# A change to a kernel

A Trainium2 kernel in raw Bass. Each change is traced through the code before it is run; then its result is given, and at the end why.

## The inputs

From the reference program:

~~~python
D_MODEL = 1024
BATCH = 1
SEQ = 256
DEPTH = 1
D_CONV = D_MODEL // 2
CONV_WIDTH = 31
N_RNN_HEADS = 4
RNN_HEAD_DIM = 128
D_RNN = N_RNN_HEADS * RNN_HEAD_DIM
RNN_CHUNK = 64
N_ATT_HEADS = 8
D_LATENT = 128
ATT_HEAD_DIM = 64
D_ATT = N_ATT_HEADS * ATT_HEAD_DIM
N_IDX_HEADS = 4
IDX_HEAD_DIM = 64
TOPK_MAX = 256
Q_BLOCK = 128
N_BUCKETS = 32
MAX_EXACT = N_BUCKETS // 2
MAX_DISTANCE = 128
N_EXPERTS = 32
TOPK_EXPERTS = 4
D_EXPERT = 256
D_SHARED = 256
ROUTE_SCALE = 2.5
MOE_BLOCK = 128
N_BRANCH = 3
DEEPNORM_ALPHA = (2 * DEPTH) ** 0.25
DEEPNORM_BETA = (8 * DEPTH) ** -0.25
LN_EPS = 1e-5
SPLITS = (2 * D_CONV,
          D_RNN, D_RNN, D_RNN, D_RNN,
          N_ATT_HEADS * D_LATENT, D_LATENT,
          N_IDX_HEADS * IDX_HEAD_DIM, IDX_HEAD_DIM, N_IDX_HEADS,
          N_BRANCH * D_MODEL)
N_IN = sum(SPLITS)
kernel_name = "hybrid_conv_hgrn2_dsa_moe_deepnorm"
_drawn_inputs = setup_inputs
def setup_inputs(seed: int = 0) -> dict:
    key = jax.random.key(seed)
    ks = jax.random.split(key, 32)
    f32 = jnp.float32
    def nrm(k, shape, scale):
        return jax.random.normal(k, shape, f32) * scale
    L, D, B = DEPTH, D_MODEL, DEEPNORM_BETA
    return {
        "x": nrm(ks[0], (BATCH, SEQ, D), 1.0),
        "ln_in_g": 1.0 + nrm(ks[1], (D,), 0.05),
        "ln_in_b": nrm(ks[2], (D,), 0.02),
        "w_in": nrm(ks[3], (L, D, N_IN), D ** -0.5),
        "b_in": nrm(ks[4], (L, N_IN), 0.02),
        "conv_dw": nrm(ks[5], (L, CONV_WIDTH, D_CONV), CONV_WIDTH ** -0.5),
        "conv_b": nrm(ks[6], (L, D_CONV), 0.02),
        "conv_ln_g": 1.0 + nrm(ks[7], (L, D_CONV), 0.05),
        "conv_ln_b": nrm(ks[8], (L, D_CONV), 0.02),
        "w_conv_proj": nrm(ks[9], (L, D_CONV, D), B * D_CONV ** -0.5),
        "hgrn_gamma": nrm(ks[10], (L, D_RNN), 0.5),
        "hgrn_norm_g": 1.0 + nrm(ks[11], (L, D_RNN), 0.05),
        "w_rnn_proj": nrm(ks[12], (L, D_RNN, D), B * D_RNN ** -0.5),
        "kv_norm_g": 1.0 + nrm(ks[13], (L, D_LATENT), 0.05),
        "w_uv": nrm(ks[14], (L, N_ATT_HEADS, D_LATENT, ATT_HEAD_DIM), B * D_LATENT ** -0.5),
        "w_att_proj": nrm(ks[15], (L, D_ATT, D), B * D_ATT ** -0.5),
        "rel_bias": nrm(ks[16], (N_BUCKETS, N_ATT_HEADS), 0.5),
        "w_out": nrm(ks[17], (L, D, D), B * D ** -0.5),
        "ln_mix_g": 1.0 + nrm(ks[18], (L, D), 0.05),
        "ln_mix_b": nrm(ks[19], (L, D), 0.02),
        "router_w": nrm(ks[20], (L, D, N_EXPERTS), D ** -0.5),
        "router_b": nrm(ks[21], (L, N_EXPERTS), 0.01),
        "w_expert_gu": nrm(ks[22], (L, N_EXPERTS, D, 2 * D_EXPERT), D ** -0.5),
        "w_expert_dn": nrm(ks[23], (L, N_EXPERTS, D_EXPERT, D), B * D_EXPERT ** -0.5),
        "w_shared_gu": nrm(ks[24], (L, D, 2 * D_SHARED), D ** -0.5),
        "w_shared_dn": nrm(ks[25], (L, D_SHARED, D), B * D_SHARED ** -0.5),
        "ln_ffn_g": 1.0 + nrm(ks[26], (L, D), 0.05),
        "ln_ffn_b": nrm(ks[27], (L, D), 0.02),
    }
def setup_inputs(seed=0):
    import zlib
    import numpy as np
    out = dict(_drawn_inputs(seed))
    spreads = {}
    factors = {'conv_b': 2.786,
     'conv_ln_b': 5.554,
     'hgrn_norm_g': 3.3,
     'kv_norm_g': 8.0,
     'ln_ffn_b': 3.12}
    for name, (base, spread) in spreads.items():
        noise = np.random.default_rng([zlib.crc32(name.encode()), seed]).standard_normal(out[name].shape)
        drawn = base * np.exp(spread * noise) if base else spread * noise
        out[name] = __import__('jax').numpy.asarray(drawn.astype(out[name].dtype))
    for name, factor in factors.items():
        out[name] = (out[name] * factor).astype(out[name].dtype)
    return out
~~~

## The kernel

This version passes the check below. Parts that the changes do not touch are left out, as marked.

~~~python
import math
from contextlib import ExitStack
import concourse.bass as bass
from concourse import mybir
F32 = mybir.dt.float32
I32 = mybir.dt.int32
U8 = mybir.dt.uint8
ALU = mybir.AluOpType
ACT = mybir.ActivationFunctionType
AX = mybir.AxisListType
P = 128
D = 1024
SEQ = 256
TB = SEQ // P
KD = D // P
# ... lines 16 to 19 left out
NH_A = 8
# ... lines 21 to 25 left out
NE = 32
# ... lines 27 to 29 left out
ALPHA = 2.0 ** 0.25
EPS = 1e-5
CAP = 64
NPAIR = NE // 2
# ... lines 34 to 43 left out
HALVES = [1, 2, 4, 8, 16, 32, 64]
def build(nc, x, ln_in_g, ln_in_b, w_in, b_in, conv_dw, conv_b, conv_ln_g, conv_ln_b, w_conv_proj,
# ... lines 46 to 51 left out
    with ctx:
        def sb(name, shape, dt=F32):
            return ctx.enter_context(nc.sbuf_tensor(name, shape, dt))
        def sem(name):
            return ctx.enter_context(nc.semaphore(name))
        ring = sb("ring", [P, WSLOTS * SLOT])
        h = sb("h", [P, TB, D])
        hT = sb("hT", [P, KD, SEQ])
        consts = sb("consts", [P, 7, P])
# ... lines 61 to 63 left out
        mv = sb("mv", [P, 4, 2])
        rstd = sb("rstd", [P, 4])
        small = sb("small", [P, 72])
        ident, ones, before, can, never, mean_w, mean_o = (consts[:, i, :] for i in range(7))
# ... lines 68 to 74 left out
        gb = gb_conv[:, 0:2 * D].rearrange("p (a d) -> p a d", a=2)
# ... lines 76 to 129 left out
        xT = mpart("late", KD, 2 * CAP)
# ... lines 131 to 133 left out
        rw = mpart("early", KD, NE)
        slot_of = [mpart("early", TB, 2 * CAP) for _ in range(3)]
        slot_gate = [mpart("early", TB, 2 * CAP) for _ in range(3)]
        hid = mpart("early", F_E)
# ... lines 138 to 143 stand in the diff
        rank_in = mpart("biases", TB, NE)
        top8 = mpart("biases", TB, 8)
        wsum = mpart("biases", TB)
        rb = mpart("biases", NE)
        cmax = mpart("biases", 1)
        iota_c = mpart("late", CAP)
        g_over = mpart("early", TB, NE)
        count = sb("count", [1, 1], I32)
# ... lines 152 to 161 stand in the diff
        s_turn = sem("turn_done")
        s_free = [sem("bank0_free"), sem("bank1_free")]
        s_sig = sem("sigmoid_ready")
# ... lines 165 to 181 left out
        s_on = sem("rnn_o_in_psum"); s_osq = sem("rnn_o_squares_ready"); s_ms = sem("rnn_ms_ready")
        s_rdg = sem("rnn_rstd_diagonal"); s_rsp = sem("rnn_rstd_spread")
# ... lines 184 to 191 stand in the diff
        s_sl = sem("expert_silu_ready"); s_hid = sem("expert_hidden_ready"); s_htp = sem("hidden_and_gates_in_psum")
        s_hg = sem("hidden_and_gates_ready"); s_dn = sem("expert_down_ready"); s_yo = sem("expert_out_ready")
        s_add = sem("expert_out_added"); s_Sf = sem("slots_found"); s_acc = sem("residual_ready")
# ... lines 195 to 201 left out
        stream = [(strip(w_in2, COL_IDX, N_IDX_COLS), KD, N_IDX_COLS)]
        free_at = [3]
        for c0, last in ((0, 7), (512, 7), (COL_AQ, 9), (COL_AQ + 512, 11), (COL_RF, 13), (COL_RQ, 15),
                         (COL_RI, 17), (COL_RG, 19)):
            stream.append((strip(w_in2, c0), KD, 512))
            free_at.append(last)
        BRANCH = [(2, w_att_proj), (0, w_conv_proj), (1, w_rnn_proj)]
        T_BR = [19, 27, 35]
        for (g, w), t0 in zip(BRANCH, T_BR):
            stream.append((w[0].rearrange("(k p) n -> p k n", p=P), 4, D))
            free_at.append(t0 + 8)
            for half in range(2):
                stream.append((strip(w_in2, COL_GATE + g * D + half * 512), KD, 512))
                free_at.append(t0 + 4 * half + 4)
        I_BR = [9, 12, 15]
        I_OUT = 18
        T_OUT = 43
        for half in range(2):
            stream.append((strip(w_out[0], half * 512), KD, 512))
            free_at.append(T_OUT + 3 + half)
        I_SGU, I_SDN = 20, 21
        stream.append((strip(w_shared_gu[0], 0), KD, 512))
        stream.append((w_shared_dn[0].rearrange("(k p) n -> p k n", p=P), 2, D))
        T_SH = T_OUT + 4
        free_at += [T_SH + 2, None]
        assert len(stream) == 22
        def slot(n, k, w):
            s = n % WSLOTS
            return ring[:, s * SLOT:s * SLOT + k * w].rearrange("p (k n) -> p k n", k=k)
        def arrived(eng, n):
            eng.wait_ge(s_w[n % WSLOTS], 16 * (n // WSLOTS + 1))
# ... lines 233 to 263 left out
            if not (isinstance(i, int) and i == 0):
                eng.wait_ge(s, value)
        block = ctx.enter_context(nc.Block())
# ... lines 267 to 273 stand in the diff
                sp.dma_start(prow[r:r + 4, :], a[0].rearrange("(m p) -> m p", p=P)).then_inc(s_par, 16)
            sp.dma_start(prow[76:78, :], b_in[0, COL_IDX + 128:COL_IDX + 384].rearrange("(m p) -> m p", p=P)).then_inc(s_par, 16)
            for z in range(2):
                sp.dma_start(prow[78:79, 64 * z:64 * z + 64],
                             b_in[0, COL_IDX + 384:COL_IDX + 448].rearrange("(m p) -> m p", p=64)).then_inc(s_par, 16)
            def load_item(i, q, j):
                s, _ = pair_item(0, q, j)
                if j < 2:
                    sp.dma_start(wslot(s).rearrange("p (k n) -> p k n", k=KD),
                                 gu_d[i * 6 + (2 * q + j)]).then_inc(s_w[s], 16)
                else:
                    sp.dma_start(wslot(s).rearrange("p (e f n) -> p e f n", e=2, f=2),
                                 dn_d[bass.ds(i * 6 + 2 * q, 2)].rearrange("e p f n -> p e f n")).then_inc(s_w[s], 16)
            def load_pair(i, q):
                for j in range(3):
                    sp.wait_ge(s_dn if j == 2 else s_gu, i * 3 + (q - 2))
                    load_item(i, q, j)
            for n, (src, k, w) in enumerate(stream):
                if n == 16:
                    sp.wait_ge(s_on, 1)
                    load_item(0, 0, 0)
                if n == 18:
                    sp.wait_ge(s_ot, 1)
                    load_item(0, 0, 2)
                if n >= WSLOTS:
                    sp.wait_ge(s_turn, free_at[n - WSLOTS])
                sp.dma_start(slot(n, k, w), src).then_inc(s_w[n % WSLOTS], 16)
            sp.wait_ge(s_turn, T_OUT)
            load_item(0, 0, 1)
            for q in range(1, 3):
                for j in range(3):
                    n = 16 + 3 * (q - 1) + j
                    if n < 21:
                        sp.wait_ge(s_turn, free_at[n])
                    else:
                        sp.wait_ge(s_sdn, 1)
# ... lines 310 to 314 left out
            with sp.If(over(sp)):
                sp.wait_ge(s_dn, NPAIR)
                def load(e):
                    after_first(sp, o_dn, e, e)
                    sp.dma_start(wslot(0).rearrange("p (k n) -> p k n", k=KD), gu_d[e]).then_inc(o_w, 16)
                    sp.dma_start(wslot(1)[:, 0:2 * D].rearrange("p (f n) -> p f n", f=2), dn_d[e]).then_inc(o_w, 16)
# ... lines 321 to 323 left out
            for b in range(TB):
                sp.wait_ge(s_y, b + 1)
                sp.dma_start(out[0, b * P:(b + 1) * P, :], h[:, b, :]).then_inc(s_out, 16)
            sp.wait_ge(s_out, 16 * TB)
        @block.gpsimd
        def _(pool_e):
# ... lines 330 to 332 left out
            def power(t):
                powers[0] += 1
                pool_e.wait_ge(s_pin, powers[0])
                pool_e.tensor_tensor(t, t, minus_half.to_broadcast((P, t.shape[1])), ALU.pow).then_inc(s_pout, 1)
            pool_e.dma_start(dw_rows[0:TAPS, :], conv_dw[0]).then_inc(s_rp, 16)
            pool_e.dma_start(relb[0:NBUCKET, :], rel_bias).then_inc(s_rp, 16)
            pool_e.dma_start(buckets[0:NBUCKET, :], c_onehot).then_inc(s_rp, 16)
            pool_e.dma_start(row_bias[:, 0:128], rows(b_in[0, COL_IDX:COL_IDX + 128], 128)).then_inc(s_rp, 16)
            pool_e.dma_start(row_bias[:, 128:132], rows(b_in[0, COL_GATE - 4:COL_GATE], 4)).then_inc(s_rp, 16)
            pool_e.dma_start(ri_bias, rows(b_in[0, COL_RI:COL_RI + 512], 512)).then_inc(s_rp, 16)
            pool_e.dma_start(kvg, rows(kv_norm_g[0], 128)).then_inc(s_rp, 16)
# ... lines 344 to 360 left out
            pool_e.dma_start(rw, router_w[0].rearrange("(k p) e -> p k e", p=P)).then_inc(s_ro, 16)
            pool_e.dma_start(rb, rows(router_b[0], NE)).then_inc(s_ro, 16)
            pool_e.wait_ge(s_turn, T_BR[1] + KD)
            for i, a in enumerate((ln_mix_g, ln_mix_b)):
                pool_e.dma_start(gb[:, i, :], rows(a[0], D)).then_inc(s_gb2, 16)
# ... lines 366 to 368 left out
            for b in range(TB):
                power(rstd[:, b:b + 1])
            pool_e.wait_ge(s_h2, TB)
            for i, a in enumerate((ln_ffn_g, ln_ffn_b)):
                pool_e.dma_start(gb[:, i, :], rows(a[0], D)).then_inc(s_gb3, 16)
            for b in range(TB):
                power(rstd[:, b:b + 1])
        @block.scalar
        def _(act):
            q = [0]
            def link(ins):
# ... lines 380 to 395 stand in the diff
            act.wait_ge(s_lbv, 2)
            nc.scalar.activation(lb_a, lb_a, ACT.Ln)
            link(nc.scalar.activation(lb_ln, lb, ACT.Ln, bias=1.0, scale=-1.0))
            act.sem_inc(s_lba, 1)
            def evac(t, outs, sem_out):
                act.wait_ge(s_turn, t + 1)
                for n, (dst, bias) in enumerate(outs):
                    ins = nc.scalar.activation(dst, banks(t % 2)[:, n * SEQ:(n + 1) * SEQ], ACT.Identity, bias=bias)
                    ins.then_inc(sem_out, 1)
                done[sem_out] = done.get(sem_out, 0) + len(outs)
                act.wait_ge(sem_out, done[sem_out])
                act.sem_inc(s_free[t % 2], 1)
            done = {}
            evac(1, [(qiT[:, 0, :], col(B_QI)), (qiT[:, 1, :], col(B_QI + 1))], s_qk)
            evac(2, [(kiT, col(B_KI))], s_qk)
            def conv_gate(c):
                t = 3 + c
                act.wait_ge(s_turn, t + 1)
                if c >= 2:
                    act.wait_ge(s_u, c - 1)
                nc.scalar.activation(gate_tmp[:, c % 2, :], banks(t % 2)[:, SEQ:2 * SEQ], ACT.Sigmoid,
# ... lines 417 to 419 left out
            nc.scalar.copy(cT, banks(5)[:, 0:SEQ]).then_inc(s_cT, 1)
# ... lines 421 to 458 left out
            for n, bk in enumerate((2, 6, 2)):
                act.wait_ge(s_pTp, n + 1)
                nc.scalar.copy(probsT[:, n].rearrange("p h t -> p (h t)"), banks(bk, 2)).then_inc(s_pT, 1)
# ... lines 462 to 467 left out
            for i in range(2):
                t = 17 + i
                act.wait_ge(s_turn, t + 1)
# ... lines 471 to 477 left out
            nc.scalar.copy(aT.rearrange("p c t -> p (c t)"), banks(6, 2)).then_inc(s_aT, 1)
            def branch_gate(br, m):
                t = T_BR[br] + m
                n = 8 * br + m
                act.wait_ge(s_turn, t + 1)
# ... lines 483 to 486 left out
                nc.scalar.activation(gate_tmp[:, n % 2, :], banks(t % 2)[:, 0:SEQ], ACT.Tanh, scale=0.5,
# ... lines 488 to 493 left out
            for m in range(KD):
# ... lines 495 to 497 left out
                if m == 6:
                    act.wait_ge(s_cn, 1)
                    for c in range(4):
                        ins = nc.scalar.activation(conv[:, c, :], conv[:, c, :], ACT.Silu, bias=col(B_CLB + c), scale=col(B_CG + c))
                    ins.then_inc(s_cT2, 1)
            for m in range(KD):
                branch_gate(1, m)
                if m == 0:
                    act.wait_ge(s_on, 1)
# ... lines 507 to 518 stand in the diff
            act.sem_inc(s_free[T_SH % 2], 1)
            act.wait_ge(s_xp, 1)
            nc.scalar.copy(xT.rearrange("p k s -> p (k s)"), banks(0, 2)).then_inc(s_xc, 1)
            def pair(i, q, last=False):
# ... lines 523 to 526 left out
                nc.scalar.activation(silu_e, banks(2)[:, 0:F_E], ACT.Silu).then_inc(s_sl, 1)
                if not last:
                    act.wait_ge(s_xp, p + 2)
                    nc.scalar.copy(xT.rearrange("p k s -> p (k s)"), banks(0, 2)).then_inc(s_xc, 1)
                act.wait_ge(s_htp, p + 1)
                if not (isinstance(p, int) and p < 3):
                    act.wait_ge(s_add, p - 2)
                nc.scalar.copy(hg[q], banks(3)).then_inc(s_hg, 1)
            for q in range(3):
                pair(0, q)
            with act.Fori(1, NPAIR // 3) as i:
                for q in range(3):
                    pair(i, q)
            pair(NPAIR // 3, 0, last=True)
            with act.If(over(act)):
# ... lines 542 to 546 left out
                with act.Fori(1, NE) as e:
                    over_silu(e)
        @block.vector
        def _(dve):
# ... lines 551 to 554 left out
                ins.then_inc(q_v, 1)
            def sync():
                dve.wait_ge(q_v, q[0])
# ... lines 558 to 587 stand in the diff
            dve.sem_inc(s_lbv, 1)
            dve.wait_ge(s_lba, 1)
            link(V.reciprocal(lb_ln, lb))
            link(V.tensor_tensor(lb, lb, lb_ln, ALU.mult))
            link(V.tensor_tensor(lb, lb, lb, ALU.subtract))
# ... lines 593 to 596 left out
            link(V.tensor_tensor(lb_a, lb_a, lb, ALU.add))
            dve.wait_ge(s_turn, 1)
            dve.wait_ge(s_rp, 16 * 7)
            for b in range(TB):
                step(V.tensor_tensor(c_tok_major[:, b, :], banks(0)[:, 256 * b:256 * b + 128], row_bias[:, 0:128], ALU.add))
                step(V.tensor_tensor(wi[:, b, :], banks(0)[:, 256 * b + 128:256 * b + 132], row_bias[:, 128:132], ALU.add))
# ... lines 603 to 608 left out
            link(V.tensor_reduce(ssq, cum[:, 0:256].rearrange("p (b c) -> p b c", b=TB), AX.X, ALU.add))
            rsqrt(crs, ssq, 1.0 / P)
# ... lines 611 to 613 left out
            def conv_in(c):
                t = 3 + c
                dve.wait_ge(s_sig, c + 1)
                V.scalar_tensor_tensor(u_pad[:, c, TAPS - 1:UW], banks(t % 2)[:, 0:SEQ], col(c),
                                       gate_tmp[:, c % 2, :], ALU.add, ALU.mult).then_inc(s_u, 1)
# ... lines 619 to 646 left out
            def conv_taps(first, end):
                sync()
                since = q[0]
                for k in range(first, end):
                    for c in range(4):
                        src = u_pad[:, c, k:k + SEQ]
# ... lines 653 to 664 left out
            for b, (lg, w, bk) in enumerate(((logits0, P, 2), (logits1, SEQ, 4))):
                dve.wait_ge(s_lg, b + 1)
                nb = w // P
                src = banks(bk, 2 * nb).rearrange("p (h s) -> p h s", h=NH_A)
# ... lines 669 to 681 left out
            V.tensor_tensor(cum, ls, fz, ALU.subtract).then_inc(s_hp, 1)
# ... lines 683 to 697 left out
            for b in range(TB):
                t = 15 + b
                dve.wait_ge(s_turn, t + 1)
                V.tensor_tensor(v_tok[:, b, :], banks(t % 2), ri_bias, ALU.add).then_inc(s_rv, 1)
# ... lines 702 to 706 left out
            def level_diff(lv):
                d = (fz, ls)[lv % 2]
                if lv < 7:
                    half = HALVES[lv]
# ... lines 711 to 736 left out
            def merge(br, m):
# ... lines 738 to 741 left out
                if br == 0:
                    V.scalar_tensor_tensor(merged[:, m, :], gate_tmp[:, n % 2, :], 1.0, y, ALU.add, ALU.mult).then_inc(s_mg, 1)
                    dve.wait_ge(s_mg, n + 1)
                    dve.sem_inc(s_free[t % 2], 1)
                else:
                    link(V.scalar_tensor_tensor(gate_tmp[:, n % 2, :], gate_tmp[:, n % 2, :], 1.0, y, ALU.add, ALU.mult))
                    dve.sem_inc(s_free[t % 2], 1)
                    V.tensor_tensor(merged[:, m, :], merged[:, m, :], gate_tmp[:, n % 2, :], ALU.add).then_inc(s_mg, 1)
# ... lines 750 to 760 left out
            for m in range(KD):
# ... lines 762 to 766 left out
                if m == 1:
                    dve.wait_ge(s_mean, 1)
                    V.tensor_tensor(conv, conv, over_blocks(banks(7)[:, 0:SEQ]), ALU.subtract).then_inc(s_cen, 1)
# ... lines 770 to 780 left out
            for m in range(KD):
                merge(1, m)
                if m == 2:
                    dve.wait_ge(s_ms, 1)
                    rsqrt(rrs, banks(2)[:, 0:8])
# ... lines 786 to 795 left out
            for m in range(KD):
                merge(2, m)
            for b in range(TB):
                for half in range(2):
                    n = 2 * b + half
                    t = T_OUT + n
                    dve.wait_ge(s_turn, t + 1)
                    hh = h[:, b, half * 512:(half + 1) * 512]
                    V.scalar_tensor_tensor(hh, hh, 2 * ALPHA, banks(t % 2), ALU.mult, ALU.add).then_inc(s_rs, 1)
# ... lines 805 to 818 stand in the diff
            sync()
            link(V.memset(top8[:, :, TOPE:8], -BANNED))
            for b in range(TB):
# ... lines 822 to 825 left out
            link(V.tensor_tensor(gate, scores, sel, ALU.mult))
            link(V.tensor_reduce(wsum, gate, AX.X, ALU.add))
            link(V.reciprocal(wsum, wsum))
            link(V.scalar_tensor_tensor(gate, gate, ROUTE_SCALE, wsum.rearrange("p (b o) -> p b o", o=1).to_broadcast((P, TB, NE)),
                                        ALU.mult, ALU.mult))
            link(V.tensor_scalar(rank_in, sel, -1000.0, 1000.0, ALU.mult, ALU.add))
            dve.wait_ge(s_rk, 1)
            link(V.tensor_tensor(rank_in, rank_in, banks(3)[:, 0:2 * NE].rearrange("p (b e) -> p b e", b=TB), ALU.add))
# ... lines 834 to 846 left out
            link(V.tensor_reduce(cmax[0:1, :], banks(3)[0:1, 64:64 + NE], AX.X, ALU.max))
            V.tensor_copy(count[:, :], cmax[0:1, :]).then_inc(s_cnt, 1)
            dve.wait_ge(s_ssl, 1)
            dve.wait_ge(s_turn, T_SH + 2)
            V.tensor_tensor(hid_s.rearrange("p f t -> p (f t)"), silu_s.rearrange("p f t -> p (f t)"), banks((T_SH + 1) % 2),
# ... lines 852 to 854 left out
            def pair(i, q_, last=False):
                p = i * 3 + q_
                if not last:
# ... lines 858 to 863 left out
                V.tensor_tensor(hid, silu_e, banks(2)[:, F_E:2 * F_E], ALU.mult).then_inc(s_hid, 1)
                dve.wait_ge(s_dn, p + 1)
                if not (isinstance(p, int) and p == 0):
                    dve.wait_ge(s_add, p)
# ... lines 868 to 870 left out
            with dve.Fori(1, NPAIR // 3) as i:
                for q_ in range(3):
# ... lines 873 to 882 stand in the diff
                                    ALU.mult).then_inc(o_h, 1)
                    dve.wait_ge(o_dn, e + 1)
                    for b in range(TB):
# ... lines 886 to 892 stand in the diff
        @block.tensor
        def _(pe):
            T = nc.tensor
            turns_on = [0, 0]
            def start_turn(t):
# ... lines 898 to 912 stand in the diff
                return ins
            def tokm(dst, w, c0, n, b, src=hT, nk=KD):
                for k in range(nk):
                    ins = T.matmul(dst, src[:, k, b * P:(b + 1) * P], w[:, k, c0:c0 + n], start=(k == 0), stop=(k == nk - 1))
                return ins
            pe.wait_ge(s_par, 16 * 10)
            pe.wait_ge(s_rp, 16 * 7)
            pe.wait_ge(s_con, 16)
            T.transpose(banks(6)[:, 0:79], prow[0:79, :], consts[0:79, 0, 0:79])
# ... lines 922 to 933 stand in the diff
            start_turn(1)
# ... lines 935 to 942 stand in the diff
                t = 3 + c
                start_turn(t)
                feat(banks(t % 2)[:, 0:SEQ], slot(1, KD, 512), c * P)
                feat(banks(t % 2)[:, SEQ:2 * SEQ], slot(2, KD, 512), c * P).then_inc(s_turn, 1)
                if c == 0:
                    pe.wait_ge(s_cr, 2)
                    for b in range(TB):
                        ins = T.transpose(banks(5)[:, b * P:(b + 1) * P], c_tok_major[:, b, :], ident)
                    ins.then_inc(s_cTp, 1)
                if c == 1:
                    pe.wait_ge(s_qk, 3)
                    pe.wait_ge(s_cT, 1)
                    for b in range(TB):
                        w = (b + 1) * P
                        for hh in range(NH_I):
                            lo = 64 * (hh % 2)
                            ins = T.matmul(banks(2 + 2 * b + hh % 2)[:, hh // 2 * w:(hh // 2 + 1) * w],
                                           qiT[lo:lo + 64, hh // 2, b * P:(b + 1) * P], kiT[lo:lo + 64, 0:w],
                                           start=True, stop=True)
                        ins.then_inc(s_sc, 1)
            def two_blocks(t, item, c0):
                arrived(pe, item)
                start_turn(t)
                w = slot(item, KD, 512)
                feat(banks(t % 2)[:, 0:SEQ], w, c0)
                feat(banks(t % 2)[:, SEQ:2 * SEQ], w, c0 + P).then_inc(s_turn, 1)
# ... lines 969 to 991 left out
            for b in range(TB):
# ... lines 993 to 995 left out
                tokm(banks(t % 2), slot(7, KD, 512), 0, 512, b).then_inc(s_turn, 1)
# ... lines 997 to 1014 left out
            for hh in range(NH_A):
                lo = 64 * (hh % 2)
# ... lines 1017 to 1039 left out
            def branch(br, m, src):
# ... lines 1041 to 1048 left out
                feat(banks(t % 2)[:, SEQ:2 * SEQ], slot(item, 4, D), m * P, src=src, nk=4).then_inc(s_turn, 1)
# ... lines 1050 to 1052 left out
            for m in range(KD):
# ... lines 1054 to 1067 left out
                if m == 4:
                    pe.wait_ge(s_cdg, 1)
                    T.matmul(banks(7)[:, SEQ:2 * SEQ], ones, cvs[:, 0:SEQ], start=True, stop=True).then_inc(s_csp, 1)
# ... lines 1071 to 1073 left out
            for hh in range(NH_R):
                o = banks(6, 2)[:, hh * SEQ:(hh + 1) * SEQ]
                T.matmul(o[:, 0:P], v_tok[:, 0, hh * P:(hh + 1) * P], inner[:, hh, 0, :], start=True, stop=True)
                T.matmul(o[:, P:SEQ], v_tok[:, 0, hh * P:(hh + 1) * P], inter[:, hh, :], start=True, stop=False)
                ins = T.matmul(o[:, P:SEQ], v_tok[:, 1, hh * P:(hh + 1) * P], inner[:, hh, 1, :], start=False, stop=True)
            ins.then_inc(s_on, 1)
            pe.wait_ge(s_cT2, 1)
            for m in range(KD):
                branch(1, m, conv)
                if m == 1:
                    pe.wait_ge(s_osq, 1)
                    for n in range(8):
                        ins = T.matmul(banks(2)[:, n:n + 1], fz[:, n * P:(n + 1) * P], mean_o[:, 0:1], start=True, stop=True)
                    ins.then_inc(s_ms, 1)
                if m == 3:
                    pe.wait_ge(s_rdg, 1)
                    for z in range(2):
                        ins = T.matmul(banks(4 + z), ones, ls[:, 512 * z:512 * z + 512], start=True, stop=True)
                    ins.then_inc(s_rsp, 1)
            pe.wait_ge(s_ot, 1)
            for m in range(KD):
                branch(2, m, oT_rnn)
            pe.wait_ge(s_mg, 24)
            for b in range(TB):
                for half in range(2):
                    t = T_OUT + 2 * b + half
# ... lines 1100 to 1122 stand in the diff
            T.matmul(banks(3)[:, NE:2 * NE], before, sel[:, 1, :], start=False, stop=True)
# ... lines 1124 to 1130 stand in the diff
                        ins = T.matmul(banks(0, 2)[:, k * P:(k + 1) * P], h[:, b, k * P:(k + 1) * P], slot_of[q][:, b, :],
                                       start=(b == 0), stop=(b == 1))
                ins.then_inc(s_xp, 1)
            def add_out(q, last=False):
                for b in range(TB):
# ... lines 1136 to 1143 stand in the diff
                p = i * 3 + q
                first = isinstance(p, int) and p == 0
                for e in range(2):
# ... lines 1147 to 1151 left out
                for k in range(KD):
                    for e in range(2):
                        w = wslot(PAIR_SLOTS[q][e]).rearrange("p (k n) -> p k n", k=KD)
                        ins = T.matmul(banks(2)[e * CAP:(e + 1) * CAP, :], xT[:, k, e * CAP:(e + 1) * CAP], w[:, k, :],
                                       start=(k == 0), stop=(k == KD - 1))
                ins.then_inc(s_gu, 1)
                if not last:
# ... lines 1159 to 1165 left out
                for f in range(2):
                    T.transpose(banks(3)[:, f * P:(f + 1) * P], hid[:, f * P:(f + 1) * P], ident)
# ... lines 1168 to 1181 left out
                for half in range(2):
                    for f in range(2):
                        for e in range(2):
                            ins = T.matmul(banks(half)[e * CAP:(e + 1) * CAP, :], hg[q][:, f * P + e * CAP:f * P + (e + 1) * CAP],
                                           w[:, e, f, half * 512:(half + 1) * 512], start=(f == 0), stop=(f == 1))
# ... lines 1187 to 1190 left out
            arrived(pe, I_SDN)
            w_sdn = slot(I_SDN, 2, D)
            for b in range(TB):
                for half in range(2):
                    for f in range(2):
                        ins = T.matmul(banks(4 + 2 * b + half), hid_s[:, f, b * P:(b + 1) * P],
                                       w_sdn[:, f, half * 512:(half + 1) * 512], start=(f == 0), stop=False)
# ... lines 1198 to 1200 left out
            with pe.Fori(1, NPAIR // 3) as i:
                for q in range(3):
                    pair(i, q)
            pair(NPAIR // 3, 0, last=True)
# ... lines 1205 to 1211 stand in the diff
                    pe.wait_ge(o_w, e * 32 + 32)
                    after_first(pe, o_h, e, e)
                    for f in range(4):
                        ins = feat(banks(f // 2)[:, (f % 2) * SEQ:(f % 2 + 1) * SEQ], wg, f * P)
# ... lines 1216 to 1218 left out
                    for b in range(TB):
                        for half in range(2):
                            ins = tokm(banks(4 + 2 * b + half), wd, half * 512, 512, b, src=hid_s, nk=2)
                    ins.then_inc(o_dn, 1)
                over_expert(0)
                with pe.Fori(1, NE) as e:
# ... lines 1225 to 1255 left out
~~~

## The check

Each version is built for the chip and then run in the instruction-level simulator with its race detector on. The run must end, and the outputs must be finite and agree with the reference within bounds. A version can fail by a data race, a semaphore race, a deadlock, NaN or inf, wrong values, a read of memory that it has not written, or a refusal by the build. The simulator fills memory that was never written with NaN and refuses most reads of bytes that still belong to an earlier tile.

## Change 1, to the kernel above

~~~diff
--- before.py
+++ after.py
@@ -138,6 +138,7 @@
         silu_e = mpart("early", F_E)
         hg = [mpart(region, 2 * F_E) for region in ("late", "early", "biases")]
         scores = mpart("biases", TB, NE)
+        scores_T = silu_e
         biased = mpart("biases", TB, NE)
         sel = mpart("biases", TB, NE)
         gate = mpart("biases", TB, NE)
@@ -152,10 +153,10 @@
         ps = ctx.enter_context(nc.psum_tensor("ps", [P, 8, 512], F32))
         def banks(a, n=1):
             return ps[:, a:a + n, :].rearrange("p b n -> p (b n)")
-        s_x = sem("x_loaded"); s_gb = sem("ln_in_params_loaded"); s_par = sem("param_rows_loaded"); s_rp = sem("other_small_params_loaded")
+        s_x = [sem("x_block0_loaded"), sem("x_block1_loaded")]; s_gb = sem("ln_in_params_loaded"); s_par = sem("param_rows_loaded"); s_rp = sem("other_small_params_loaded")
         s_con = sem("consts_loaded"); s_lm = sem("level_masks_loaded")
         s_w = [sem(f"weights_in_slot{i}") for i in range(WSLOTS + 3)]
-        s_h = sem("h_ready"); s_hTp = sem("hT_in_psum"); s_hT = sem("hT_ready")
+        s_h = sem("h_ready"); s_hTp = sem("hT_in_psum"); s_hT = [sem("hT_block0_ready"), sem("hT_block1_ready")]
         s_prT = sem("params_in_psum"); s_pr = sem("params_ready")
         s_pin = sem("power_base_ready"); s_pout = sem("power_ready")
         s_bd = sem("bias_by_dist_ready"); s_bdd = sem("bias_by_dist_in_dram"); s_T = sem("dist_bias_loaded"); s_uvl = sem("value_weights_loaded")
@@ -184,8 +185,8 @@
         s_ot = sem("rnn_oT_ready")
         s_mg = sem("merged_ready"); s_rs = sem("mix_residual_ready")
         s_gb2 = sem("ln_mix_params_loaded"); s_gb3 = sem("ln_ffn_params_loaded")
-        s_h2 = sem("h2_ready"); s_h2Tp = sem("h2T_in_psum"); s_h2T = sem("h2T_ready")
-        s_ro = sem("router_loaded"); s_rl = sem("router_logits_ready"); s_rsg = sem("router_scores_ready")
+        s_h2 = sem("h2_ready"); s_h2Tp = sem("h2T_in_psum"); s_h2T = [sem("h2T_block0_ready"), sem("h2T_block1_ready")]
+        s_ro = sem("router_loaded"); s_rl = sem("router_logits_ready"); s_rsg = sem("router_scores_ready"); s_rst = sem("router_scores_token_major")
         s_sel = sem("selection_ready"); s_rk = sem("ranks_ready"); s_cnt = sem("count_ready")
         s_ssl = sem("shared_silu_ready"); s_sh = sem("shared_hidden_ready"); s_sdn = sem("shared_down_ready")
         s_S = sem("slots_ready"); s_xp = sem("xT_in_psum"); s_xc = sem("xT_ready"); s_gu = sem("expert_up_ready")
@@ -267,7 +268,7 @@
         @block.sync
         def _(sp):
             for b in range(TB):
-                sp.dma_start(h[:, b, :], x[0, b * P:(b + 1) * P, :]).then_inc(s_x, 16)
+                sp.dma_start(h[:, b, :], x[0, b * P:(b + 1) * P, :]).then_inc(s_x[b], 16)
             sp.dma_start(prow[0:32, :], b_in[0, 0:4096].rearrange("(m p) -> m p", p=P)).then_inc(s_par, 16)
             sp.dma_start(prow[32:56, :], b_in[0, COL_GATE:COL_GATE + 3072].rearrange("(m p) -> m p", p=P)).then_inc(s_par, 16)
             for r, a in ((56, conv_b), (60, conv_ln_g), (64, conv_ln_b), (68, hgrn_gamma), (72, hgrn_norm_g)):
@@ -380,16 +381,19 @@
                 q[0] += 1
                 ins.then_inc(q_a, 1)
                 act.wait_ge(q_a, q[0])
+            def hT_out(ready, done):
+                act.wait_ge(ready, 1)
+                nc.scalar.copy(hT[:, :, 0:P], banks(2, 2).rearrange("p (k t) -> p k t", k=KD)).then_inc(done[0], 1)
+                act.wait_ge(ready, 2)
+                nc.scalar.copy(hT[:, 0:4, P:SEQ], banks(4).rearrange("p (k t) -> p k t", k=4)).then_inc(done[1], 1)
             for i, a in enumerate((ln_in_g, ln_in_b)):
                 act.dma_start(gb[:, i, :], a.rearrange("(a n) -> a n", a=1).to_broadcast((P, D))).then_inc(s_gb, 16)
             act.dma_start(consts[:, :, :], c_f32).then_inc(s_con, 16)
-            for i in range(2):
-                act.wait_ge(s_hTp, 2 * i + 1)
-                nc.scalar.copy(hT[:, 4 * i:4 * i + 2, :].rearrange("p k t -> p (k t)"), banks(2 + 2 * i)).then_inc(s_hT, 1)
             act.wait_ge(s_prT, 1)
             nc.scalar.copy(params[:, 0:79], banks(6)[:, 0:79]).then_inc(s_pr, 1)
             nc.scalar.copy(dw.rearrange("p c k -> p (c k)"), banks(7)[:, 0:4 * TAPS]).then_inc(s_pr, 1)
             nc.scalar.copy(bdist[0:NH_A, :], banks(6)[0:NH_A, 128:512]).then_inc(s_bd, 1)
+            hT_out(s_hTp, s_hT)
             act.wait_ge(s_pr, 2)
             act.wait_ge(s_lbv, 1)
             nc.scalar.activation(lb, lb, ACT.Exp).then_inc(s_lba, 1)
@@ -507,12 +511,9 @@
                     nc.scalar.activation(fz, banks(6, 2), ACT.Square).then_inc(s_osq, 1)
             for m in range(KD):
                 branch_gate(2, m)
-            act.wait_ge(s_h2Tp, 1)
-            nc.scalar.copy(hT[:, :, 0:P], banks(2, 2).rearrange("p (k t) -> p k t", k=KD)).then_inc(s_h2T, 1)
-            act.wait_ge(s_h2Tp, 2)
-            nc.scalar.copy(hT[:, 0:4, P:SEQ], banks(4).rearrange("p (k t) -> p k t", k=4)).then_inc(s_h2T, 1)
+            hT_out(s_h2Tp, s_h2T)
             act.wait_ge(s_rl, 1)
-            nc.scalar.activation(scores.rearrange("p b e -> p (b e)"), banks(2)[:, 0:2 * NE], ACT.Sigmoid).then_inc(s_rsg, 1)
+            nc.scalar.activation(scores_T[0:NE, :], banks(2)[0:NE, 0:SEQ], ACT.Sigmoid).then_inc(s_rsg, 1)
             act.wait_ge(s_turn, T_SH + 1)
             nc.scalar.activation(silu_s.rearrange("p f t -> p (f t)"), banks(T_SH % 2), ACT.Silu).then_inc(s_ssl, 1)
             act.wait_ge(s_ssl, 1)
@@ -558,30 +559,32 @@
             def link(ins):
                 step(ins)
                 sync()
-            def rsqrt(dst, src, scale=1.0, eps=EPS):
+            def ask_rsqrt(dst, src, scale=1.0, eps=EPS):
                 rs[0] += 1
                 V.tensor_scalar(dst, src, scale, eps, ALU.mult, ALU.add).then_inc(s_pin, 1)
+            def rsqrt(dst, src, scale=1.0):
+                ask_rsqrt(dst, src, scale)
                 dve.wait_ge(s_pout, rs[0])
             rs = [0]
-            def layer_norm(t, i, done, eps=EPS, stats_done=False):
+            def layer_norm(t, i, done, eps=EPS, stats_done=False, gb_ready=None):
                 if not stats_done:
                     for half in range(2):
                         step(V.bn_stats(stats[:, 2 * i + half, :], t[:, half * 512:(half + 1) * 512]))
                 sync()
                 link(V.bn_aggr(mv[:, i, :], stats[:, 2 * i:2 * i + 2, :].rearrange("p a s -> p (a s)")))
-                rsqrt(rstd[:, i:i + 1], mv[:, i, 1:2], eps=eps)
-                link(V.tensor_scalar(t, t, mv[:, i, 0:1], rstd[:, i:i + 1], ALU.subtract, ALU.mult))
-                link(V.tensor_tensor(t, t, gb[:, 0, :], ALU.mult))
-                V.tensor_tensor(t, t, gb[:, 1, :], ALU.add).then_inc(done, 1)
-            dve.wait_ge(s_gb, 32)
-            dve.wait_ge(s_x, 32)
-            for b in range(TB):
-                layer_norm(h[:, b, :], b, s_h)
+                ask_rsqrt(rstd[:, i:i + 1], mv[:, i, 1:2], eps=eps)
+                if gb_ready:
+                    dve.wait_ge(*gb_ready)
+                link(V.scalar_tensor_tensor(t, t, mv[:, i, 0:1], gb[:, 0, :], ALU.subtract, ALU.mult))
+                dve.wait_ge(s_pout, rs[0])
+                V.scalar_tensor_tensor(t, t, rstd[:, i:i + 1], gb[:, 1, :], ALU.mult, ALU.add).then_inc(done, 1)
+            for b in range(TB):
+                dve.wait_ge(s_x[b], 16)
+                layer_norm(h[:, b, :], b, s_h, gb_ready=(s_gb, 32))
             dve.wait_ge(s_h, 2)
             step(V.memset(u_pad[:, :, 0:TAPS - 1], 0.0))
-            for i in range(2):
-                dve.wait_ge(s_hTp, 2 * i + 2)
-                V.tensor_copy(hT[:, 4 * i + 2:4 * i + 4, :].rearrange("p k t -> p (k t)"), banks(3 + 2 * i)).then_inc(s_hT, 1)
+            dve.wait_ge(s_hTp, 2)
+            V.tensor_copy(hT[:, 4:8, P:SEQ], banks(5).rearrange("p (k t) -> p k t", k=4)).then_inc(s_hT[1], 1)
             dve.wait_ge(s_pr, 1)
             link(V.tensor_scalar(params[:, B_GATE:B_GATE + 24], params[:, B_GATE:B_GATE + 24], 0.5, None, ALU.mult))
             link(V.tensor_tensor(lb, params[:, B_GAM:B_GAM + 4], params[:, B_GAM:B_GAM + 4], ALU.subtract))
@@ -805,14 +808,13 @@
                     dve.wait_ge(s_rs, n + 1)
                     dve.sem_inc(s_free[t % 2], 1)
                     step(V.bn_stats(stats[:, 2 * b + half, :], hh))
-                if b == 0:
-                    dve.wait_ge(s_gb2, 32)
-                layer_norm(h[:, b, :], b, s_h2, eps=4 * EPS, stats_done=True)
+                layer_norm(h[:, b, :], b, s_h2, eps=4 * EPS, stats_done=True, gb_ready=(s_gb2, 32))
             dve.wait_ge(s_h2Tp, 2)
-            V.tensor_copy(hT[:, 4:8, P:SEQ], banks(5).rearrange("p (k t) -> p k t", k=4)).then_inc(s_h2T, 1)
-            dve.wait_ge(s_rsg, 1)
+            V.tensor_copy(hT[:, 4:8, P:SEQ], banks(5).rearrange("p (k t) -> p k t", k=4)).then_inc(s_h2T[1], 1)
+            dve.wait_ge(s_rst, 1)
             dve.wait_ge(s_ro, 32)
             dve.wait_ge(q_g, 3)
+            link(V.tensor_copy(scores.rearrange("p b e -> p (b e)"), banks(4)[:, 0:2 * NE]))
             link(V.tensor_tensor(biased, scores, rb.rearrange("p (o e) -> p o e", o=1).to_broadcast((P, TB, NE)), ALU.add))
             for b in range(TB):
                 step(V.max(top8[:, b, :], biased[:, b, :]))
@@ -873,10 +875,12 @@
                     pair(i, q_)
             pair(NPAIR // 3, 0, last=True)
             for b in range(TB):
-                dve.wait_ge(s_add, NPAIR + b)
-                V.scalar_tensor_tensor(h[:, b, :], h[:, b, :], ALPHA, banks(4 + 2 * b, 2), ALU.mult, ALU.add).then_inc(s_acc, 1)
+                for half in range(2):
+                    dve.wait_ge(s_add, NPAIR + 2 * b + half)
+                    hh = h[:, b, half * 512:(half + 1) * 512]
+                    V.scalar_tensor_tensor(hh, hh, ALPHA, banks(4 + 2 * b + half), ALU.mult, ALU.add).then_inc(s_acc, 1)
             with dve.If(over(dve)):
-                dve.wait_ge(s_acc, TB)
+                dve.wait_ge(s_acc, 2 * TB)
                 with dve.Fori(0, NE) as e:
                     dve.wait_ge(o_sl, e + 1)
                     V.tensor_tensor(hid_s.rearrange("p f t -> p (f t)"), silu_s.rearrange("p f t -> p (f t)"), banks(1),
@@ -886,7 +890,7 @@
                         V.scalar_tensor_tensor(h[:, b, :], banks(4 + 2 * b, 2), g_over[:, b, bass.ds(e, 1)], h[:, b, :],
                                                ALU.mult, ALU.add).then_inc(o_acc, 1)
                     dve.wait_ge(o_acc, e * 2 + 2)
-            dve.wait_ge(s_acc, TB)
+            dve.wait_ge(s_acc, 2 * TB)
             dve.wait_ge(s_gb3, 32)
             for b in range(TB):
                 layer_norm(h[:, b, :], b, s_y)
@@ -898,15 +902,11 @@
                 if turns_on[t % 2]:
                     pe.wait_ge(s_free[t % 2], turns_on[t % 2])
                 turns_on[t % 2] += 1
-            def transpose_h(ready, done):
-                for bank in range(4):
-                    for kk in range(2):
-                        for b in range(TB):
-                            if bank == 0 and kk == 0:
-                                pe.wait_ge(ready, b + 1)
-                            ins = T.transpose(banks(2 + bank)[:, kk * SEQ + b * P:kk * SEQ + (b + 1) * P],
-                                              h[:, b, (2 * bank + kk) * P:(2 * bank + kk + 1) * P], ident)
-                    ins.then_inc(done, 1)
+            def transpose_h(ready, done, b):
+                pe.wait_ge(ready, b + 1)
+                for k in range(KD):
+                    ins = T.transpose(banks(2 + 2 * b, 2)[:, k * P:(k + 1) * P], h[:, b, k * P:(k + 1) * P], ident)
+                ins.then_inc(done, 1)
             def feat(dst, w, c0, m=P, src=hT, nk=KD):
                 for k in range(nk):
                     ins = T.matmul(dst, w[:, k, c0:c0 + m], src[:, k, :], start=(k == 0), stop=(k == nk - 1))
@@ -922,12 +922,13 @@
             for c in range(4):
                 T.transpose(banks(7)[:, c * TAPS:(c + 1) * TAPS], dw_rows[0:TAPS, c * P:(c + 1) * P], consts[0:TAPS, 0, 0:TAPS])
             T.matmul(banks(6)[0:NH_A, 128:512], relb[0:NBUCKET, :], buckets[0:NBUCKET, :], start=True, stop=True).then_inc(s_prT, 1)
-            transpose_h(s_h, s_hTp)
-            pe.wait_ge(s_hT, 4)
+            for b in range(TB):
+                transpose_h(s_h, s_hTp, b)
             arrived(pe, 0)
             wI = slot(0, KD, N_IDX_COLS)
             start_turn(0)
             for b in range(TB):
+                pe.wait_ge(s_hT[b], 1 + b)
                 tokm(banks(0)[:, 256 * b:256 * b + 128], wI, 0, 128, b)
                 ins = tokm(banks(0)[:, 256 * b + 128:256 * b + 132], wI, 448, 4, b)
             ins.then_inc(s_turn, 1)
@@ -935,8 +936,11 @@
             feat(banks(1)[:, 0:SEQ], wI, 128)
             feat(banks(1)[:, SEQ:2 * SEQ], wI, 256).then_inc(s_turn, 1)
             start_turn(2)
-            feat(banks(0)[0:64, 0:SEQ], wI, 384, m=64)
-            feat(banks(0)[64:128, 0:SEQ], wI, 384, m=64).then_inc(s_turn, 1)
+            for k in range(KD):
+                for lo in (0, 64):
+                    ins = T.matmul(banks(0)[lo:lo + 64, 0:SEQ], wI[:, k, 384:448], hT[:, k, :],
+                                   start=(k == 0), stop=(k == KD - 1))
+            ins.then_inc(s_turn, 1)
             arrived(pe, 1)
             arrived(pe, 2)
             for c in range(4):
@@ -1100,23 +1104,33 @@
                     arrived(pe, I_OUT + half)
                     start_turn(t)
                     tokm(banks(t % 2), slot(I_OUT + half, KD, 512), 0, 512, b, src=merged).then_inc(s_turn, 1)
-            for b in range(TB):
-                pe.wait_ge(s_h2, b + 1)
-                for k in range(KD):
-                    ins = T.transpose(banks(2 + 2 * b, 2)[:, k * P:(k + 1) * P], h[:, b, k * P:(k + 1) * P], ident)
-                ins.then_inc(s_h2Tp, 1)
+                    if b == 1 and half == 0:
+                        transpose_h(s_h2, s_h2Tp, 0)
+            def shared_up(g, b):
+                t = T_SH + g
+                if b == 0:
+                    start_turn(t)
+                w = slot(I_SGU, KD, 512)
+                for f in range(2):
+                    for k in range(KD):
+                        ins = T.matmul(banks(t % 2)[:, f * SEQ + b * P:f * SEQ + (b + 1) * P],
+                                       w[:, k, (2 * g + f) * P:(2 * g + f + 1) * P], hT[:, k, b * P:(b + 1) * P],
+                                       start=(k == 0), stop=(k == KD - 1))
+                if b == 1:
+                    ins.then_inc(s_turn, 1)
+            arrived(pe, I_SGU)
+            pe.wait_ge(s_h2T[0], 1)
+            shared_up(0, 0)
+            transpose_h(s_h2, s_h2Tp, 1)
             pe.wait_ge(s_ro, 32)
-            pe.wait_ge(s_h2T, 3)
-            for b in range(TB):
-                ins = tokm(banks(2)[:, b * NE:(b + 1) * NE], rw, 0, NE, b)
-            ins.then_inc(s_rl, 1)
-            arrived(pe, I_SGU)
-            def shared_up(g):
-                t = T_SH + g
-                start_turn(t)
-                feat(banks(t % 2)[:, 0:SEQ], slot(I_SGU, KD, 512), 2 * g * P)
-                feat(banks(t % 2)[:, SEQ:2 * SEQ], slot(I_SGU, KD, 512), (2 * g + 1) * P).then_inc(s_turn, 1)
-            shared_up(0)
+            pe.wait_ge(s_h2T[1], 2)
+            feat(banks(2)[0:NE, 0:SEQ], rw, 0, m=NE).then_inc(s_rl, 1)
+            shared_up(1, 0)
+            pe.wait_ge(s_rsg, 1)
+            for b in range(TB):
+                ins = T.transpose(banks(4)[:, b * NE:(b + 1) * NE], scores_T[0:NE, b * P:(b + 1) * P], consts[0:NE, 0, 0:NE])
+            ins.then_inc(s_rst, 1)
+            shared_up(0, 1)
             pe.wait_ge(s_sel, 1)
             T.matmul(banks(3)[:, 0:NE], before, sel[:, 0, :], start=True, stop=True)
             T.matmul(banks(3)[:, NE:2 * NE], ones, sel[:, 0, :], start=True, stop=False)
@@ -1124,7 +1138,7 @@
             for b in range(TB):
                 ins = T.matmul(banks(3)[:, 64:64 + NE], ones, sel[:, b, :], start=(b == 0), stop=(b == 1))
             ins.then_inc(s_rk, 1)
-            shared_up(1)
+            shared_up(1, 1)
             def gather(q):
                 for k in range(KD):
                     for b in range(TB):
@@ -1136,8 +1150,8 @@
                     for half in range(2):
                         ins = T.matmul(banks(4 + 2 * b + half), hg[q][:, F_E + b * P:F_E + (b + 1) * P],
                                        yo[:, half * 512:(half + 1) * 512], start=False, stop=last)
-                    if last:
-                        ins.then_inc(s_add, 1)
+                        if last:
+                            ins.then_inc(s_add, 1)
                 if not last:
                     ins.then_inc(s_add, 1)
             def pair(i, q, last=False):
@@ -1205,7 +1219,7 @@
             pe.wait_ge(s_yo, NPAIR)
             add_out(0, last=True)
             with pe.If(over(pe)):
-                pe.wait_ge(s_acc, TB)
+                pe.wait_ge(s_acc, 2 * TB)
                 wg = wslot(0).rearrange("p (k n) -> p k n", k=KD)
                 wd = wslot(1)[:, 0:2 * D].rearrange("p (f n) -> p f n", f=2)
                 def over_expert(e):
~~~

### Trace

**Step 1. The hunks in order.**
- `scores_T = silu_e` adds a name on the "early" part `silu_e`.
- `s_x`, `s_hT` and `s_h2T` become lists of two semaphores; `s_rst` is new.
- SP loads x block b on `s_x[b]`.
- ACT: `hT_out` replaces two copy sequences. In the prologue it moves behind the params, dw and bdist copies. The sigmoid now reads `banks(2)[0:NE, 0:SEQ]` and writes `scores_T[0:NE, :]`.
- DVE: `ask_rsqrt` is split from `rsqrt`. `layer_norm` uses two fused operations and `gb_ready`. One hT copy from bank 5 remains per phase, and `scores` is copied from bank 4.
- DVE tail: four half-row residuals, with `s_add` waits NPAIR + 2b + half and `s_acc` waits 2*TB.
- PE: per-block `transpose_h`; turn 0 waits per block; turn 2 interleaves two column halves; transpose of block 0 falls after turn 45; `shared_up(g, b)`; transposed router logits; transposes back into bank 4; `s_add` per half on the last add.

**Step 2. Prologue loads and layer norm.** Block b waits `dve.wait_ge(s_x[b], 16)`, a full DMA count on its own semaphore. gb is first read after `dve.wait_ge(*gb_ready)`, (s_gb, 32), which covers both rows. The arithmetic is (t − mean)·g, then ·rstd + b: the old formula reordered. Operand forms match the existing `scalar_tensor_tensor` calls: (in0 op scalar) op in1, with [P,1] scalars in SBUF.

Could rstd be read stale? DVE writes it with inc `s_pin`; Pool waits, does the power in place and incs `s_pout`; DVE waits `rs[0]` before the last operation. The first fused operation reads mv, which `link(V.bn_aggr(...))` completed, and t, whose result is linked. The Trainium skill's page on the Vector engine says that the automatic DRAIN does not make a same-engine read-after-write safe and names a semaphore as one cure; each such wait is present.

**Step 3. The last layer-norm operation now reads rstd without a link.** Can a later write to `rstd[:, i]` overtake it? First to second use: `dve.wait_ge(s_h, 2)` closes that. Second to third: DVE waits `s_gb3` 32, and Pool issues those DMAs only after `s_h2` reaches TB. The same chain protects gb row 1, still read by that operation. No hazard remains.

`rsqrt` lost its eps argument; printed callers `rsqrt(crs, ssq, 1.0 / P)` and `rsqrt(rrs, ...)` do not pass it. Callers in left-out lines cannot be checked.

**Step 4. hT in the prologue.** PE b=0: `s_h`≥1, eight transposes into banks 2 and 3, `s_hTp`=1. b=1: banks 4 and 5, `s_hTp`=2. ACT copies banks 2-3 (`s_hT[0]`=1), then bank 4; DVE copies bank 5; together `s_hT[1]`=2. PE waits `1 + b`: 1 for block 0, 2 for block 1. The value 2 needs both increments, so either order meets it alike. Shapes are [128,8,128] and [128,4,128] on both sides. ACT and DVE never share a bank.

Does the new ACT order cycle? It waits `s_prT`, which PE raises before the h transposes, and then `s_hTp`, which needs `s_h` from DVE. DVE reaches `s_h` without ACT compute. DVE's `s_pr` wait comes later and ACT satisfies it before hT_out. No cycle. Turn 1 reads all of hT after both waits.

**Step 5. Turn 2.** For k=0: start on partitions 0-63 and start on 64-127 of bank 0; k=7 stops both. Would the second start clear the first group's bits? By the Trainium skill's PSUM page, the cleared region is the bank times the written quadrants: 0-1 against 2-3. The groups are disjoint. Operands are [128,64] and [128,256], and the result is the same.

**Step 6. Output projection and h2.** PE runs turns 43, 44, 45, then waits `s_h2`≥1. DVE needs turns 43 and 44, `s_gb2` (Pool gate turn 35) and Pool's power for block 0, none of which needs turn 46. Then PE does turn 46, whose bank was freed after turn 44's residual. DVE is then at turn 45 with its data ready. The order moves forward.

Does ACT overwrite hT too early? Turns 43-46 read merged, and the last hT readers precede the block 0 transposes on PE; matmuls complete in program order, so `s_h2Tp` covers them.

**Step 7. shared_up.** T_SH = 47. `shared_up(0, 0)` starts turn 47 (bank 1, freed after 45) and writes columns 0-127 and 256-383 from hT block 0, guarded by `s_h2T[0]`≥1. ACT's concurrent write is hT columns 128-255, disjoint. `shared_up(1, 0)` starts turn 48 (bank 0, freed after 46). `shared_up(0, 1)` raises `s_turn` to 48; `shared_up(1, 1)` raises it to 49. ACT waits 48 and DVE 49, the right banks in the right order. Each group runs start to stop before another begins in that bank; a later start clears bits, not data, so finished columns stay. The weight slot is released at T_SH + 2 = 49, after all reads.

**Step 8. Router path.** `feat(banks(2)[0:NE, 0:SEQ], rw, 0, m=NE)` gives experts on 32 partitions and tokens on 256 columns. Bank 2 was drained (`s_h2T[0]`), and hT is complete (`s_h2T[1]`≥2). The sigmoid writes 32×256; `banks(3)` copied into 2*F_E columns gives F_E = 256, so it fits. PE waits `s_rsg`, then transposes [32,128] to [128,32] with a 32×32 identity into bank 4 columns 0-31 and 32-63. ACT had finished bank 4. DVE waits `s_rst`, copies (b e) order into `scores`, linked before `biased`.

Does shared-down overwrite bank 4 too soon? PE waits `s_sel`, which depends on that linked copy. Bank 2 is rewritten by pair 0 only after `s_rsg`.

Cycle question: DVE waits `s_rst`; PE needs `s_rsg`; ACT needs only `s_rl`. PE's `s_sel` wait comes after `s_rst` is raised. It progresses.

**Step 9. The bytes of silu_e.** They are now written before the first pair. The mapping of "early" is left out. `rw` and the slots are separate parts of it. Earlier PE users precede `s_rl`; DVE users precede `s_h2`, raised behind `sync()`. The later silu write needs `s_gu`, issued after PE's transposes of `scores_T`. Whether another live buffer overlaps cannot be read, but all branch work is over by then, and gb, h and the shared buffers already coexist with `silu_e`.

**Step 10. Tail counts.** Non-last adds for 15 pairs give `s_add`=15. The last add gives 16, 17, 18, 19 for banks 4, 5, 6, 7. DVE waits 16+2b+half: the same values, each reading the bank just closed while PE writes another. `s_acc` reaches 4 and both the overflow paths and the final norm wait 4. In-loop waits stay at most 15.

**Step 11. Weighing.** No fault was found in the printed lines. The riskiest access is `scores_T` on `silu_e` together with the bank 4 reuse; `pe.wait_ge(s_rsg, 1)`, `s_rst` and `s_sel` close it. Remaining doubt lies in left-out lines, such as the early region's mapping. The forecast is a pass.

Verdict before the run: it passes the check (chance of passing: 88 in 100).

### Result

The version passed the check.

## Why change 1 passed

A near version failed with a semaphore race:

~~~text
SemaphoreRace: DVE (I-672) increments semaphore 118:hT_ready from 1 to 2 and is not ordered after PE (I-1705)'s wait for it >= 1, which can be met by Activation (I-304) (incremented it to 1) and also by this update: on hardware the wait may pass after either.
~~~

From that version to this one (the hunks that bear on the fault; 3 others are left out):

~~~diff
--- before.py
+++ after.py
@@ -157,5 +157,5 @@
         s_con = sem("consts_loaded"); s_lm = sem("level_masks_loaded")
         s_w = [sem(f"weights_in_slot{i}") for i in range(WSLOTS + 3)]
-        s_h = sem("h_ready"); s_hTp = sem("hT_in_psum"); s_hT = sem("hT_ready")
+        s_h = sem("h_ready"); s_hTp = sem("hT_in_psum"); s_hT = [sem("hT_block0_ready"), sem("hT_block1_ready")]
         s_prT = sem("params_in_psum"); s_pr = sem("params_ready")
         s_pin = sem("power_base_ready"); s_pout = sem("power_ready")
@@ -384,7 +384,7 @@
             def hT_out(ready, done):
                 act.wait_ge(ready, 1)
-                nc.scalar.copy(hT[:, :, 0:P], banks(2, 2).rearrange("p (k t) -> p k t", k=KD)).then_inc(done, 1)
+                nc.scalar.copy(hT[:, :, 0:P], banks(2, 2).rearrange("p (k t) -> p k t", k=KD)).then_inc(done[0], 1)
                 act.wait_ge(ready, 2)
-                nc.scalar.copy(hT[:, 0:4, P:SEQ], banks(4).rearrange("p (k t) -> p k t", k=4)).then_inc(done, 1)
+                nc.scalar.copy(hT[:, 0:4, P:SEQ], banks(4).rearrange("p (k t) -> p k t", k=4)).then_inc(done[1], 1)
             for i, a in enumerate((ln_in_g, ln_in_b)):
                 act.dma_start(gb[:, i, :], a.rearrange("(a n) -> a n", a=1).to_broadcast((P, D))).then_inc(s_gb, 16)
@@ -585,5 +585,5 @@
             step(V.memset(u_pad[:, :, 0:TAPS - 1], 0.0))
             dve.wait_ge(s_hTp, 2)
-            V.tensor_copy(hT[:, 4:8, P:SEQ], banks(5).rearrange("p (k t) -> p k t", k=4)).then_inc(s_hT, 1)
+            V.tensor_copy(hT[:, 4:8, P:SEQ], banks(5).rearrange("p (k t) -> p k t", k=4)).then_inc(s_hT[1], 1)
             dve.wait_ge(s_pr, 1)
             link(V.tensor_scalar(params[:, B_GATE:B_GATE + 24], params[:, B_GATE:B_GATE + 24], 0.5, None, ALU.mult))
@@ -929,5 +929,5 @@
             start_turn(0)
             for b in range(TB):
-                pe.wait_ge(s_hT, 1 + 2 * b)
+                pe.wait_ge(s_hT[b], 1 + b)
                 tokm(banks(0)[:, 256 * b:256 * b + 128], wI, 0, 128, b)
                 ins = tokm(banks(0)[:, 256 * b + 128:256 * b + 132], wI, 448, 4, b)
~~~

The weakest place is PE's early start on block 0 of hT. Two engines signal hT copies. ACT copies banks 2 and 3, then bank 4. DVE copies bank 5 once `s_hTp` is 2.

In the near version all three copies incremented one `s_hT`, and PE waited `1 + 2 * b`, that is 1 and then 3. Both transposes come before that wait on PE, so DVE's bank 5 increment could supply the 1 while ACT's block 0 copy was unfinished. The message names this: DVE (I-672) against PE (I-1705)'s wait >= 1, also met by Activation (I-304). The deciding rule comes from the message: a wait must not be satisfiable by an unordered alternative update.

Here `done[0]` has one increment, ACT's. `done[1]` has two, from ACT and DVE, and `pe.wait_ge(s_hT[b], 1 + b)` asks for 1 on the first and 2 on the second, so a wait passes only when all copies of that block are done. The kernel before the change waited for 4, the full count.

The h2T pair differed: by the code, even with one semaphore, PE issues `transpose_h(s_h2, s_h2Tp, 1)` after its wait for 1, so DVE's increment was already ordered behind it.

The trace in hindsight. The forecast was right. Step 4 decided it: it counted `s_hT[0]`=1 and `s_hT[1]`=2 correctly and saw that 2 needs both increments. It did not say why one shared count would fail, and step 11 ranked `scores_T` as riskier.

Step 7 is false in "ACT's concurrent write is hT columns 128-255": that copy waits `s_h2Tp` 2, raised by transposes PE issues after `shared_up(0, 0)`, so that ordering, not only disjoint columns, protects it.

Step 9 rested on left-out lines: the layout behind `mpart`, and the wait before `silu_e` is written in the pair loop. Step 3 left other `rsqrt` callers open. The pass settles these doubts for the simulator only; no chip run is shown.

To carry over. When a full-count wait is split into per-block waits, list every engine that increments the semaphore and check whether an increment for a later block can meet the earlier block's value; where each increment is 1, as here, a partial count is sound only where the code orders the other increments after the wait or after the increments that the wait counts.
